# A change to a kernel

A Trainium2 kernel in Tile. Each change is traced through the code before it is run; then its result is given, and at the end why.

## The reference

~~~python
import math
import jax, jax.numpy as jnp
from jax import lax
import numpy as np
D_MODEL = 1024
BATCH = 1
SEQ = 1024
DEPTH = 1
HEAD_DIM = 64
MIX_WIDTH = D_MODEL
A_HEADS = (MIX_WIDTH // 2) // HEAD_DIM
A_KV_HEADS = 2
A_GROUP = A_HEADS // A_KV_HEADS
B_HEADS = (MIX_WIDTH // 2) // HEAD_DIM
WINDOW = 128
BLOCK = 128
D_FF = 4 * D_MODEL
EPS = 1e-6
A_Q_W = A_HEADS * HEAD_DIM
A_KV_W = A_KV_HEADS * HEAD_DIM
B_W = B_HEADS * HEAD_DIM
IN_SPLITS = tuple(np.cumsum([A_Q_W, A_KV_W, A_KV_W, B_W, B_W, B_W]).tolist())
IN_WIDTH = A_Q_W + 2 * A_KV_W + 3 * B_W + B_HEADS
kernel_name = "hybrid_swa_sinks_fox_sqrelu"
def rmsnorm(x, g):
    x32 = x.astype(jnp.float32)
    y = x32 * lax.rsqrt(jnp.mean(x32 * x32, axis=-1, keepdims=True) + EPS)
    return (y * g.astype(jnp.float32)).astype(x.dtype)
def alibi_slopes(n):
    return jnp.exp2(-(8.0 / n) * (jnp.arange(n, dtype=jnp.float32) + 1.0))
def swa_sinks_attention(q, k, v, sinks):
    b, s, _, d = q.shape
    nb = s // BLOCK
    scale = 1.0 / math.sqrt(d)
    qb = q.reshape(b, nb, BLOCK, A_KV_HEADS, A_GROUP, d)
    pad = ((0, 0), (BLOCK, 0), (0, 0), (0, 0))
    kp = jnp.pad(k, pad).reshape(b, nb + 1, BLOCK, A_KV_HEADS, d)
    vp = jnp.pad(v, pad).reshape(b, nb + 1, BLOCK, A_KV_HEADS, d)
    kb = jnp.concatenate([kp[:, :-1], kp[:, 1:]], axis=2)
    vb = jnp.concatenate([vp[:, :-1], vp[:, 1:]], axis=2)
    scores = jnp.einsum('bnqkgd,bnskd->bnkgqs', qb, kb).astype(jnp.float32) * scale
    qpos = BLOCK + jnp.arange(BLOCK)
    kpos = jnp.arange(2 * BLOCK)
    dist = qpos[:, None] - kpos[None, :]
    band = (dist >= 0) & (dist < WINDOW)
    first_pad = (jnp.arange(nb) == 0)[:, None, None] & (kpos < BLOCK)[None, None, :]
    valid = band[None] & ~first_pad
    slopes = alibi_slopes(A_HEADS).reshape(A_KV_HEADS, A_GROUP)
    alibi = -slopes[:, :, None, None] * dist.astype(jnp.float32)[None, None]
    scores = scores + alibi[None, None]
    scores = jnp.where(valid[None, :, None, None], scores, -jnp.inf)
    sink = sinks.astype(jnp.float32).reshape(1, 1, A_KV_HEADS, A_GROUP, 1, 1)
    m = jnp.maximum(jnp.max(scores, axis=-1, keepdims=True), sink)
    p = jnp.exp(scores - m)
    denom = jnp.sum(p, axis=-1, keepdims=True) + jnp.exp(sink - m)
    p = (p / denom).astype(v.dtype)
    out = jnp.einsum('bnkgqs,bnskd->bnqkgd', p, vb)
    return out.reshape(b, s, A_HEADS, d)
def forgetting_attention(q, k, v, log_f):
    b, s, h, d = q.shape
    nb = s // BLOCK
    scale = 1.0 / math.sqrt(d)
    c = jnp.cumsum(log_f, axis=1)
    c_keys = jnp.transpose(c, (0, 2, 1))
    qb = jnp.moveaxis(q.reshape(b, nb, BLOCK, h, d), 1, 0)
    cb = jnp.moveaxis(c.reshape(b, nb, BLOCK, h), 1, 0)
    kpos = jnp.arange(s)
    def block_step(args):
        qi, ci, i = args
        sc = jnp.einsum('bqhd,bshd->bhqs', qi, k).astype(jnp.float32) * scale
        bias = jnp.transpose(ci, (0, 2, 1))[..., None] - c_keys[:, :, None, :]
        qpos = i * BLOCK + jnp.arange(BLOCK)
        causal = kpos[None, :] <= qpos[:, None]
        sc = jnp.where(causal[None, None], sc + bias, -jnp.inf)
        p = jax.nn.softmax(sc, axis=-1).astype(v.dtype)
        return jnp.einsum('bhqs,bshd->bqhd', p, v)
    out = lax.map(block_step, (qb, cb, jnp.arange(nb)))
    return jnp.moveaxis(out, 0, 1).reshape(b, s, h, d)
def setup_inputs(seed: int = 0) -> dict:
    key = jax.random.key(seed)
    ks = jax.random.split(key, 14)
    f32 = jnp.float32
    x = jax.random.normal(ks[0], (BATCH, SEQ, D_MODEL), f32)
    attn_norm_g = 1.0 + 0.02 * jax.random.normal(ks[1], (D_MODEL,), f32)
    w_in = jax.random.normal(ks[2], (D_MODEL, IN_WIDTH), f32) * D_MODEL ** -0.5
    b_forget = 2.0 + 0.5 * jax.random.normal(ks[3], (B_HEADS,), f32)
    q_norm_a = 1.0 + 0.02 * jax.random.normal(ks[4], (HEAD_DIM,), f32)
    k_norm_a = 1.0 + 0.02 * jax.random.normal(ks[5], (HEAD_DIM,), f32)
    sink_logits = 0.5 * jax.random.normal(ks[6], (A_HEADS,), f32)
    q_norm_b = 1.0 + 0.02 * jax.random.normal(ks[7], (HEAD_DIM,), f32)
    k_norm_b = 1.0 + 0.02 * jax.random.normal(ks[8], (HEAD_DIM,), f32)
    w_out = jax.random.normal(ks[9], (MIX_WIDTH, D_MODEL), f32) * MIX_WIDTH ** -0.5
    mlp_norm_g = 1.0 + 0.02 * jax.random.normal(ks[10], (D_MODEL,), f32)
    w_up = jax.random.normal(ks[11], (D_MODEL, D_FF), f32) * D_MODEL ** -0.5
    w_down = jax.random.normal(ks[12], (D_FF, D_MODEL), f32) * D_FF ** -0.5
    return {"x": x, "attn_norm_g": attn_norm_g, "w_in": w_in, "b_forget": b_forget,
            "q_norm_a": q_norm_a, "k_norm_a": k_norm_a, "sink_logits": sink_logits,
            "q_norm_b": q_norm_b, "k_norm_b": k_norm_b, "w_out": w_out,
            "mlp_norm_g": mlp_norm_g, "w_up": w_up, "w_down": w_down}
def reference(x, attn_norm_g, w_in, b_forget, q_norm_a, k_norm_a, sink_logits,
              q_norm_b, k_norm_b, w_out, mlp_norm_g, w_up, w_down):
    b, s, _ = x.shape
    for _layer in range(DEPTH):
        xn = rmsnorm(x, attn_norm_g)
        proj = jnp.einsum('bsd,de->bse', xn, w_in)
        qa, ka, va, qb, kb, vb, f_logit = jnp.split(proj, IN_SPLITS, axis=-1)
        qa = rmsnorm(qa.reshape(b, s, A_HEADS, HEAD_DIM), q_norm_a)
        ka = rmsnorm(ka.reshape(b, s, A_KV_HEADS, HEAD_DIM), k_norm_a)
        va = va.reshape(b, s, A_KV_HEADS, HEAD_DIM)
        out_a = swa_sinks_attention(qa, ka, va, sink_logits)
        qb = rmsnorm(qb.reshape(b, s, B_HEADS, HEAD_DIM), q_norm_b)
        kb = rmsnorm(kb.reshape(b, s, B_HEADS, HEAD_DIM), k_norm_b)
        vb = vb.reshape(b, s, B_HEADS, HEAD_DIM)
        log_f = jax.nn.log_sigmoid(f_logit.astype(jnp.float32) + b_forget.astype(jnp.float32))
        out_b = forgetting_attention(qb, kb, vb, log_f)
        mixed = jnp.concatenate([out_a.reshape(b, s, A_Q_W), out_b.reshape(b, s, B_W)], axis=-1)
        x = x + jnp.einsum('bse,ed->bsd', mixed, w_out)
        hn = rmsnorm(x, mlp_norm_g)
        hid = jnp.square(jax.nn.relu(jnp.einsum('bsd,df->bsf', hn, w_up)))
        x = x + jnp.einsum('bsf,fd->bsd', hid, w_down)
    return x
_drawn_inputs = setup_inputs
def setup_inputs(seed=0):
    import zlib
    import numpy as np
    out = dict(_drawn_inputs(seed))
    spreads = {}
    factors = {'attn_norm_g': 4.898,
     'q_norm_a': 8.0,
     'k_norm_a': 8.0,
     'q_norm_b': 8.0,
     'k_norm_b': 8.0,
     'mlp_norm_g': 8.97,
     'sink_logits': 8.0}
    for name, (base, spread) in spreads.items():
        noise = np.random.default_rng([zlib.crc32(name.encode()), seed]).standard_normal(out[name].shape)
        drawn = base * np.exp(spread * noise) if base else spread * noise
        out[name] = __import__('jax').numpy.asarray(drawn.astype(out[name].dtype))
    for name, factor in factors.items():
        out[name] = (out[name] * factor).astype(out[name].dtype)
    return out
~~~

## The kernel

This version passes the check below. Parts that the changes do not touch are left out, as marked.

~~~python
import math
from contextlib import ExitStack, nullcontext
import concourse.bass as bass
import concourse.tile as tile
from concourse import mybir
from concourse._compat import with_exitstack
F32 = mybir.dt.float32
F32R = mybir.dt.float32r
BF16 = mybir.dt.bfloat16
AF = mybir.ActivationFunctionType
ALU = mybir.AluOpType
AX = mybir.AxisListType
PSUM = bass.MemoryType.PSUM
P = 128
D = 1024
S = 1024
KT = D // P
NT = S // P
HD = 64
NH = 8
FF = 4096
NF = FF // P
NJ = NF // 2
EPS = 1e-6
WN = 392
WL = 416
NW = 7
NWARM = 7
HPO = 8000
HPA = 5000
NU = 4
NS = 4
DEPTH = 2
LAST_CS = (slice(0, 256), slice(256, 512))
LAST = (6, 7, 0, 1, 2, 3, 4, 5)
ORDER_B = (0, 2, 1, 3)
ORDER_END = (1, 3, 0, 2)
PACE = (
# ... lines 39 to 44 left out
SPLITS = ((0, 4), (0, 7), (1, 1), (1, 4), (1, 6), (2, 5), (3, 3))
BIG = 1e30
@with_exitstack
def hybrid_layer(
    ctx: ExitStack,
    tc: tile.TileContext,
    xT: bass.AP,
    x: bass.AP,
    vecs: bass.AP,
    w_a0: bass.AP,
    w_a1: bass.AP,
    w_b: bass.AP,
    w_o: bass.AP,
    w_u: bass.AP,
    w_d: bass.AP,
    yT: bass.AP,
):
    nc = tc.nc
    def mm(out, lhsT, rhs, start, stop):
        return nc.tensor.matmul(out, lhsT, rhs, start=start, stop=stop)
    def split(hi, lo, src, hi_eng, lo_eng):
        if hi_eng is nc.scalar:
            hi_eng.copy(hi, src)
        else:
            hi_eng.tensor_copy(hi, src)
        return lo_eng.tensor_tensor(out=lo, in0=src, in1=hi.bitcast(F32), op=ALU.subtract)
    def rsqrt(pool, out, t, shape, tag):
        r0 = pool.tile(shape, F32, tag=tag + "r0", name="r0")
        u = pool.tile(shape, F32, tag=tag + "u", name="u")
        nc.scalar.activation(r0, t, AF.Ln)
        nc.scalar.activation(r0, r0, AF.Exp, scale=-0.5)
        nc.vector.tensor_tensor(out=u, in0=r0, in1=r0, op=ALU.mult)
        nc.vector.tensor_tensor(out=u, in0=u, in1=t, op=ALU.mult)
        nc.vector.tensor_scalar(
            out=u, in0=u, scalar1=-0.5, scalar2=1.5, op0=ALU.mult, op1=ALU.add
        )
        nc.vector.tensor_tensor(out=out, in0=r0, in1=u, op=ALU.mult)
    cp = ctx.enter_context(tc.tile_pool(name="cp", bufs=1))
    ident = cp.tile([P, P], F32, name="ident")
    nc.gpsimd.memset(ident, 0.0)
    nc.gpsimd.affine_select(
        out=ident, in_=ident, pattern=[[-1, P]], compare_op=ALU.not_equal,
        fill=1.0, base=0, channel_multiplier=1,
    )
    ones1 = cp.tile([P, 1], F32, name="ones1")
    nc.vector.memset(ones1, 1.0)
    vt = cp.tile([P, 68], F32, name="vt")
# ... lines 92 to 94 left out
    nsnk = cp.tile([P, NH], F32, name="nsnk")
    gqk = cp.tile([P, 2], F32, name="gqk")
    def small_vectors():
        nc.vector.tensor_scalar_mul(nsnk, snk, -1.0)
        for i in range(2):
            nc.vector.tensor_tensor(
                out=gqk[:, i : i + 1], in0=vec[:, 2 * i : 2 * i + 1],
                in1=vec[:, 2 * i + 1 : 2 * i + 2], op=ALU.mult,
            )
        nc.vector.tensor_scalar_mul(gqk, gqk, -0.25 / math.sqrt(HD))
    rstd = cp.tile([P, NT], F32, name="rstd")
    ep2 = cp.tile([P, NT], F32, name="ep2")
    rqk = cp.tile([P, NT, 6], F32, name="rqk")
# ... lines 108 to 114 left out
    nm_a, dn_a = (cp.tile([P, NH, NT], F32, name=name) for name in ("nm_a", "dn_a"))
    dn_b = [cp.tile([P, 2, NT], F32, name=f"dn_b{i}") for i in range(2)]
    o = {"zl": ctx.enter_context(
        tc.tile_pool(name="zl", bufs=1, side="left", reuse_waits="tile")
    )}
    def slot(tag, name, shape, dt=F32, pool=None):
        pool = o[pool or ("zx" if tag == "w6" else "zw" if tag[0] == "w" else "zl")]
        return pool.tile([P] + shape, dt, tag=tag, name=name, bufs=1)
    X = [
# ... lines 124 to 126 left out
    def x_part(j, k, rows):
        c, r0 = divmod(rows.start, 512)
        return X[c][k // 2][:, j, k % 2, r0 : r0 + rows.stop - rows.start]
    st_in = ExitStack()
    wp = st_in.enter_context(tc.tile_pool(name="wp", bufs=1, side="left"))
    at = ExitStack()
    ap1 = at.enter_context(tc.tile_pool(name="ap1", bufs=1, side="right"))
    ap2 = at.enter_context(tc.tile_pool(name="ap2", bufs=1, side="right"))
    ap3 = at.enter_context(tc.tile_pool(name="ap3", bufs=1, side="right"))
    qk_t = lambda name: ap1.tile([P, NT, 384], F32, tag="qk", name=name, bufs=2)
    def w_tiles(n):
        w = wp.tile([P, 2 * WL], F32R, tag="w", name="w", bufs=8)
        wr = wp.tile([P, WN], F32, tag="wr", name="wr", bufs=3)
        lo = 384 if n == 384 else 400
        return wr, w[:, :n], w[:, lo : lo + n]
    st0 = ExitStack()
    ps0 = st0.enter_context(tc.tile_pool(name="ps0", bufs=1, space=PSUM))
    qps = [ps0.tile([P, 512], F32, name=f"qps{t}") for t in range(NT)]
    warm = ap2.tile([P, 512], BF16, tag="u", name="warm", bufs=NU)
    nc.vector.memset(warm, 0.0)
    for _ in range(NWARM):
        mm(qps[7], warm[:, :P], warm, True, True)
    halves = [slice(c * 512, (c + 1) * 512) for c in range(2)]
    for k in range(KT):
        xr = ap2.tile([P, S], F32, tag="s", name="xr", bufs=NS)
        wr, wh, wl = w_tiles(384)
        ga = wr[:, 384:385]
        pieces = (slice(0, 256), slice(256, 512), halves[1]) if k == 0 else halves
        if k == 0:
            nc.sync.dma_start(wr[:, :385], w_a0[:, k, :])
        for i, cs in enumerate(pieces):
            eng = nc.scalar if k == 0 and i == 0 else nc.sync
            eng.dma_start(xr[:, cs], xT[k * P : (k + 1) * P, cs])
            if k and i == 0:
                nc.sync.dma_start(wr[:, :385], w_a0[:, k, :])
        if k == 0:
            nc.scalar.preload_act_table_set("natural_log_exp_and_others")
        if k == 2:
            nc.scalar.dma_start(vt[:, :28], vecs)
        split(wh, wl, wr[:, :384], nc.vector, nc.gpsimd if k else nc.vector)
        for cs in pieces:
            hi, lo = (x_part(j, k, cs) for j in range(2))
            nc.scalar.activation(hi, xr[:, cs], AF.Copy, scale=ga)
            last_x = nc.vector.scalar_tensor_tensor(
                out=lo, in0=xr[:, cs], scalar=ga,
                in1=hi.bitcast(F32), op0=ALU.mult, op1=ALU.subtract,
            )
        if k == 2:
            small_vectors()
        passes = ((0, wh), (0, wl), (1, wh))
        order = (
            [(t, j) for j in range(3) for t in range(NT)] if k == 0
            else [(t, j) for t in (range(NT) if k < KT - 1 else LAST) for j in range(3)]
        )
        for t, j in order:
            part_, w_ = passes[j]
            mm(
                qps[t][:, :384], x_part(part_, k, slice(t * P, (t + 1) * P)), w_,
                k == 0 and j == 0, k == KT - 1 and j == 2,
            )
    q0 = qk_t("q0")
    for t in LAST:
        eng = (nc.vector.tensor_copy, nc.scalar.copy)[t % 2]
        eng(q0[:, t, :], qps[t][:, :384])
    st0.close()
    psa = ExitStack()
    pa = psa.enter_context(tc.tile_pool(name="pa", bufs=1, space=PSUM, reuse_waits="tile"))
    psd = ExitStack()
    pd = psd.enter_context(tc.tile_pool(name="pd", bufs=2, space=PSUM, reuse_waits="tile"))
    copied, squared = [], []
    def load_w(src, n):
        his, los = [], []
        for k in range(KT):
            wr, wh, wl = w_tiles(n)
            nc.sync.dma_start(wr[:, :n], src[:, k, :])
            with ExitStack() as behind:
                for ins in (copied[-1], squared[-1]) if copied and k > 2 else ():
                    behind.enter_context(tc.issue_after(ins))
                behind.enter_context(tc.high_priority(offset=HPO))
                split(wh, wl, wr[:, :n], nc.scalar, nc.gpsimd)
            his.append(wh)
            los.append(wl)
        return his, los
    middle = []
    def proj(w, n, t):
        his, los = w
        ps = pd.tile([P, 512], F32, tag="pd", name="ps")
        tsl = slice(t * P, (t + 1) * P)
        for k in range(KT):
            hi, lo = (x_part(j, k, tsl) for j in range(2))
            mm(ps[:, :n], hi, his[k], k == 0, False)
            mm(ps[:, :n], hi, los[k], False, False)
            pe = mm(ps[:, :n], lo, his[k], False, k == KT - 1)
            if k == KT // 2:
                middle.append(pe.ins)
        return ps
    def qknorm(x, nh, tlo, thi, r=None):
        n = thi - tlo
        w = nh * HD
        ss, r0, u = (
            ap3.tile([P, 16], F32, tag=tag, name=tag, bufs=2)[:, : n * nh]
            for tag in ("ss", "sr0", "su")
        )
        m = n // 2
        for i in range(2):
            sq = ap2.tile([P, 512], F32, tag="sq", name="sq", bufs=1)[:, : m * w]
            xv = x[:, tlo + i * m : tlo + (i + 1) * m, :w]
            square = nc.gpsimd.tensor_tensor(
                out=sq.rearrange("p (t c) -> p t c", t=m), in0=xv, in1=xv, op=ALU.mult
            )
            if i == 0:
                squared.append(square.ins)
            nc.vector.tensor_reduce(
                out=ss[:, i * m * nh : (i + 1) * m * nh],
                in_=sq.rearrange("p (g d) -> p g d", d=HD), axis=AX.X, op=ALU.add,
            )
        th = lambda a: a.rearrange("p (t h) -> p t h", h=nh)
        nc.vector.scalar_tensor_tensor(
            out=th(ss), in0=th(ss), scalar=1.0 / HD,
            in1=ep2[:, tlo:thi].unsqueeze(2).to_broadcast([P, n, nh]),
            op0=ALU.mult, op1=ALU.add,
        )
        nc.scalar.activation(r0, ss, AF.Ln)
        nc.scalar.activation(r0, r0, AF.Exp, scale=-0.5)
        nc.vector.tensor_tensor(out=u, in0=r0, in1=r0, op=ALU.mult)
        nc.vector.tensor_tensor(out=u, in0=u, in1=ss, op=ALU.mult)
        na = nh + (2 if r is not None else 0)
        if r is None:
            rv = ap3.tile([P, 16], F32, tag="r", name="r", bufs=2)[:, : n * nh]
# ... lines 256 to 258 left out
        nc.vector.scalar_tensor_tensor(
            out=rv[:, :, :nh], in0=th(u), scalar=3.0, in1=th(r0),
            op0=ALU.subtract, op1=ALU.mult,
        )
        for t in range(n):
            xt = x[:, tlo + t, : na * HD].rearrange("p (h d) -> p h d", d=HD)
            nc.gpsimd.tensor_tensor(
                out=xt, in0=xt, in1=rv[:, t].unsqueeze(2).to_broadcast([P, na, HD]), op=ALU.mult
            )
    def split_v(src, name):
        v = ap1.tile([P, NT, P], F32R, tag="v", name=name, bufs=2)
        nc.vector.tensor_copy(v[:, :, :HD], src)
        nc.gpsimd.tensor_tensor(
            out=v[:, :, HD:], in0=src, in1=v[:, :, :HD].bitcast(F32), op=ALU.subtract
        )
        return v
    def q_split(hi, lo, src, gain):
        nc.scalar.activation(hi, src, AF.Copy, scale=gain)
        nc.vector.scalar_tensor_tensor(
            out=lo, in0=src, scalar=gain, in1=hi.bitcast(F32), op0=ALU.mult, op1=ALU.subtract
        )
    def turn(x, col, w, c, name):
        pt = pa.tile([P, 512], F32, tag="tr", name=name, bufs=3)
        for j in range(4):
            nc.tensor.transpose(
                pt[:w, j * P : (j + 1) * P], x[:, 4 * c + j, col : col + w], ident
            )
        return pt
    marks = []
    def paced():
        return tc.issue_after(marks[-1]) if marks else nullcontext()
    qa, va = {}, []
    rows_of = [slice(h * HD, (h + 1) * HD) for h in range(2)]
    def tiles_q_a(g, c):
        for j in range(2):
            qa[g, j, c] = ap2.tile([P, 2, 512], F32R, tag="q1", name=f"q1a{g}{j}", bufs=4)
    def make_q_a(g, c, j):
        x, col = (((q0, 0), (q3, 0)), ((q3, P), (q3, 2 * P)))[g][j]
        q1 = qa[g, j, c]
        pt = turn(x, col, P, c, "ptq")
        for h in range(2):
            r, ro = rows_of[h], rows_of[1 - h]
            q_split(q1[r, h, :], q1[ro, h, :], pt[r, :], gqk[r, 0:1])
    def make_q_b(x, p):
        q1 = [ap2.tile([P, S], F32R, tag="q1", name=f"q1b{p}{h}", bufs=4) for h in range(2)]
        for c in range(2):
            cs = slice(c * 512, (c + 1) * 512)
            pt = turn(x, 0, P, c, "ptq")
            for h in range(2):
                r, ro = rows_of[h], rows_of[1 - h]
                q_split(q1[h][r, cs], q1[h][ro, cs], pt[r, :], gqk[r, 1:2])
        return q1
    k2_of = [ap2.tile([P, S], F32R, name=f"k2z{i}") for i in range(2)]
    def k_split(k1, i, src, cs, both):
        r, ro = rows_of[i], rows_of[1 - i]
        nc.scalar.copy(k1[r, cs], src)
        nc.scalar.copy(k1[ro, cs], src)
        for rr in (r, ro) if both else (r,):
            nc.vector.tensor_tensor(
                out=k2_of[i][rr, cs], in0=src, in1=k1[r, cs].bitcast(F32), op=ALU.subtract
            )
    k1a = {}
    def make_k_a(x, col, c):
        cs = slice(c * 512, (c + 1) * 512)
        pt = turn(x, col, P, c, "ptk")
        for g in range(2):
            if c == 0:
                k1a[g] = ap2.tile([P, S], F32R, tag="k1", name=f"k1a{g}", bufs=2)
            k_split(k1a[g], g, pt[rows_of[g], :], cs, True)
    def make_k_b(x, col, p, h):
        k1 = ap2.tile([P, S], F32R, tag="k1", name=f"k1b{p}{h}", bufs=2)
        if p == 0:
            nc.gpsimd.memset(k2_of[h][rows_of[1 - h], :].bitcast(F32), 0.0)
        for c in range(2):
            cs = slice(c * 512, (c + 1) * 512)
            pt = turn(x, col + h * HD, HD, c, "ptk")
            k_split(k1, h, pt[:HD, :], cs, False)
        return k1
    def evict_pt(pt, cols):
        hi = ap2.tile([P, 512], F32R, tag="pth", name="pth", bufs=3)
        lo = ap2.tile([P, 512], F32R, tag="ptl", name="ptl", bufs=3)
        nc.scalar.copy(hi[:, cols], pt[:, cols])
        nc.vector.tensor_tensor(
            out=lo[:, cols], in0=pt[:, cols], in1=hi[:, cols].bitcast(F32), op=ALU.subtract
        )
        return hi, lo
    wa1 = load_w(w_a1, 392)
    rt = cp.tile([P, NT], F32, name="rt")
    for t in range(NT):
        xq = ap2.tile([P, S], F32, tag="s", name="xq", bufs=NS)
        nc.sync.dma_start(xq, x[t * P : (t + 1) * P, :])
        nc.scalar.activation(xq, xq, AF.Square, accum_out=rt[:, t : t + 1])
    nc.vector.tensor_scalar(
        out=rt, in0=rt, scalar1=1.0 / D, scalar2=EPS, op0=ALU.mult, op1=ALU.add
    )
    rsqrt(cp, rstd, rt, [P, NT], "rx")
    nc.vector.tensor_scalar_mul(ep2, rt, EPS)
    nc.vector.tensor_copy(rqk[:, :, 4:], rstd.unsqueeze(2).to_broadcast([P, NT, 2]))
    q3 = qk_t("q3")
    z = ap2.tile([P, NH, NT], F32, tag="zes", name="z", bufs=1)
    for t in range(0, NT, 4):
        qknorm(q0, 4, t, t + 4, rqk)
    ab = [ap2.tile([P, 4, 256], F32, tag="bias", name=f"ab{g}", bufs=2) for g in range(2)]
    dist = ap2.tile([P, 256], F32, tag="mt", name="dist", bufs=2)
    nc.gpsimd.iota(
        dist, pattern=[[-1, 256]], base=P, channel_multiplier=1,
        allow_small_or_imprecise_dtypes=True,
    )
    nc.gpsimd.affine_select(
        out=dist, in_=dist, pattern=[[-1, 256]], compare_op=ALU.is_ge, fill=BIG,
        base=P, channel_multiplier=1,
    )
    nc.gpsimd.affine_select(
        out=dist, in_=dist, pattern=[[1, 256]], compare_op=ALU.is_ge, fill=BIG,
        base=-1, channel_multiplier=-1,
    )
    with tc.issue_after(last_x.ins):
        for h in range(NH):
            nc.vector.tensor_scalar_mul(ab[h // 4][:, h % 4, :], dist, 2.0 ** -(h + 1))
    before = cp.tile([NH * NT, NH, NT], F32, name="before")
    nc.gpsimd.memset(before, 1.0)
    for pattern, base, sign in (
        ([[NT, NH], [1, NT]], -1, -1),
        ([[-NT, NH], [0, NT]], 0, 1),
        ([[NT, NH], [0, NT]], NT - 1, -1),
    ):
        nc.gpsimd.affine_select(
            out=before, in_=before, pattern=pattern, compare_op=ALU.is_ge, fill=0.0,
            base=base, channel_multiplier=sign,
        )
    def wa1_tile(t):
        with paced():
            ps = proj(wa1, 392, t)
        with tc.high_priority(offset=HPA):
            copied.append(nc.scalar.copy(q3[:, t, :], ps[:, :384]).ins)
            nc.scalar.activation(
                z[:, :, t], ps[:, 384:392], AF.Copy, scale=rstd[:, t : t + 1]
            )
            if t % 2:
                qknorm(q3, 6, t - 1, t + 1)
    def forget_gates():
# ... lines 400 to 403 left out
        zt = ap2.tile([P, 4, NT * NH], F32, tag="sq", name="zt", bufs=1)
        ze, zs, zp = zt[:, 0], zt[:, 1], zt[:, 2]
        nc.vector.scalar_tensor_tensor(out=ze, in0=zf, scalar=-1.0, in1=zf, op0=ALU.mult, op1=ALU.min)
        nc.scalar.activation(ze, ze, AF.Exp)
        nc.vector.tensor_scalar(out=zs, in0=ze, scalar1=2.0, scalar2=None, op0=ALU.add)
        nc.vector.reciprocal(zs, zs)
        nc.vector.tensor_tensor(out=zs, in0=zs, in1=ze, op=ALU.mult)
        nc.vector.tensor_tensor(out=ze, in0=zs, in1=zs, op=ALU.mult)
        nc.vector.tensor_scalar_mul(zp, ze, 2.0 / 17.0)
        for n in (15, 13, 11, 9, 7, 5, 3):
            nc.vector.scalar_tensor_tensor(
                out=zp, in0=zp, scalar=2.0 / n, in1=ze, op0=ALU.add, op1=ALU.mult
            )
        nc.vector.scalar_tensor_tensor(out=zp, in0=zp, scalar=2.0, in1=zs, op0=ALU.add, op1=ALU.mult)
        nc.vector.scalar_tensor_tensor(
            out=zt[:, 3], in0=zf, scalar=0.0, in1=zp,
            op0=ALU.min, op1=ALU.subtract,
        )
        pt = pa.tile([P, 512], F32, tag="tr", name="ptf", bufs=3)
        nc.tensor.transpose(pt[: NH * NT, :P], zt[:, 3], ident)
        cum = ap2.tile([P, 256], F32, tag="mt", name="cum", bufs=2)[: NH * NT, :P]
        nc.vector.tensor_tensor_scan(
            out=cum, data0=ones1[: NH * NT].to_broadcast([NH * NT, P]),
            data1=pt[: NH * NT, :P], initial=0.0, op0=ALU.mult, op1=ALU.add,
        )
        off = pa.tile([P, 512], F32, tag="tr", name="off", bufs=3)
# ... lines 430 to 433 left out
        offs = ap3.tile([NH * NT, 1], F32, name="offs")
# ... lines 435 to 437 left out
        )
        nc.sync.dma_start(c_d.rearrange("h (t q) -> (h t) q", q=P), cum)
    def start_a():
        for c in range(2):
            tiles_q_a(0, c)
        for t in range(2):
            wa1_tile(t)
        for c in range(2):
            wa1_tile(2 + c)
            with tc.issue_after(middle[-1]):
                prep(make_k_a, q0, P, c)
            prep(make_q_a, 0, c, 0)
        for g in range(2):
            va.append(split_v(q0[:, :, 256 + g * HD : 256 + (g + 1) * HD], f"va{g}"))
        prep(make_q_a, 0, 0, 1)
        for t in range(4, NT):
            wa1_tile(t)
        prep(make_q_a, 0, 1, 1)
    def scores_a(g, i):
        lo = 0 if i else P
        kr = slice(max(i - 1, 0) * P, max(i - 1, 0) * P + 256)
        pts = [
            ap2.tile([P, 2, 256], F32, tag=("u", "s")[j], name=f"sa{j}", bufs=(NU, NS)[j])
            for j in range(2)
        ]
        nm, dn = (a[:, 4 * g : 4 * g + 4, i] for a in (nm_a, dn_a))
        for h in range(2):
            sp = pa.tile([P, 2, 256], F32, tag="sc", name="sp", bufs=2)
            for j in range(2):
                qs = qa[g, j, i // 4][:, h, (i % 4) * P : (i % 4 + 1) * P]
                mm(sp[:, j, :], qs, k1a[g][:, kr], True, False)
                pe = mm(sp[:, j, :], qs, k2_of[g][:, kr], False, True)
            for j in range(2):
                hh = 2 * j + h
                n = 256 - lo
                nc.vector.tensor_tensor_reduce(
                    out=pts[j][:, h, lo:], in0=sp[:, j, :n], in1=ab[g][:, hh, lo:],
                    scale=1.0, scalar=nsnk[:, 4 * g + hh : 4 * g + hh + 1],
                    op0=ALU.add, op1=ALU.min, accum_out=nm[:, hh : hh + 1],
                )
        for hh in range(4):
            pr = pts[hh // 2][:, hh % 2, lo:]
            nc.scalar.activation(
                pr, pr, AF.Exp, scale=-1.0, bias=nm[:, hh : hh + 1],
                accum_out=dn[:, hh : hh + 1],
            )
        marks.append(pe.ins)
        return pts
    def mix_a(pts, g, i):
        pv = pa.tile([P, 512], F32, tag="pv", name="pv", bufs=1)
        kbs = ([i - 1] if i else []) + [i]
        for n, kb in enumerate(kbs):
            tp = pa.tile([P, 512], F32, tag="tr", name="tpa", bufs=3)
            c0 = (kb - i + 1) * P
            for hh in range(4):
                nc.tensor.transpose(
                    tp[:, hh * P : (hh + 1) * P], pts[hh // 2][:, hh % 2, c0 : c0 + P], ident
                )
            hi, lo_ = evict_pt(tp, slice(0, 512))
            mm(pv, va[g][:, kb, :], hi, n == 0, False)
            mm(pv, va[g][:, kb, :], lo_, False, n == len(kbs) - 1)
        tmp = ap2.tile([P, 512], F32, tag="mixr", name="tmp", bufs=2)[:HD]
        nc.scalar.copy(tmp, pv[HD:, :])
        mt = ap2.tile([P, 2, P], F32, tag="mt", name="mta", bufs=2)
        hv = lambda a: a.rearrange("p (j h q) -> p h j q", j=2, h=2)
        for h in range(2):
            nc.vector.tensor_tensor(
# ... lines 505 to 509 left out
    def inverse_to(first, dn, n):
        pt = pa.tile([P, 512], F32, tag="tr", name="ptn", bufs=3)
        nc.tensor.transpose(pt[: n * NT, :P], dn.rearrange("p h t -> p (h t)"), ident)
        rd = ap2.tile([P, 256], F32, tag="mt", name="rd", bufs=2)[: NH * NT, :P]
        nc.vector.reciprocal(rd[: n * NT], pt[: n * NT, :P])
        nc.sync.dma_start(
            rd_d[first : first + n].rearrange("h (t q) -> (h t) q", q=P), rd[: n * NT]
        )
    def inverse_a():
        es = ap2.tile([P, NH, NT], F32, tag="zes", name="es", bufs=1)
        nc.vector.tensor_tensor(
            out=es, in0=nm_a, in1=snk.unsqueeze(2).to_broadcast([P, NH, NT]), op=ALU.add
        )
        nc.scalar.activation(es, es, AF.Exp)
        nc.vector.tensor_tensor(out=dn_a, in0=dn_a, in1=es, op=ALU.add)
        inverse_to(0, dn_a, NH)
    def split_mix(e):
        got = {}
        def load():
            for c in range(2):
                cs = slice(c * 512, (c + 1) * 512)
                m, q = got[c] = [
                    ap2.tile([P, 512], dt, tag=n, name=n, bufs=2)
                    for n, dt in (("mixr", F32), ("mixn", F32R))
                ]
                nc.sync.dma_start(m, mix_d[e][:, cs])
                for h in range(2):
                    nc.sync.dma_start(
                        q[rows_of[h], :].bitcast(F32), rd_d[2 * e + h, cs].partition_broadcast(HD)
                    )
        def make(c):
            m, q = got[c]
            lo = ap2.tile([P, 512], F32R, tag="mixs", name="mixs", bufs=1)
            with tc.issue_after(mixed[-1]):
                nc.vector.tensor_tensor(out=m, in0=m, in1=q.bitcast(F32), op=ALU.mult)
            split(q, lo, m, nc.scalar, nc.gpsimd)
            for part_, t in enumerate((q, lo)):
                nc.sync.dma_start(
                    mixs_d[e][part_][:, c * 512 : (c + 1) * 512], t.bitcast(F32)
                )
        return [load, lambda: make(0), lambda: make(1)]
    mixed = []
    def project_b(p):
        got = {}
        def tile_t(t):
            if t == 0:
                got["w"] = load_w(w_b[p], 384)
                qkb[p] = qk_t(f"qkb{p}")
            qk = qkb[p]
            with paced():
                ps = proj(got["w"], 384, t)
            with tc.high_priority(offset=HPO):
                copied.append(nc.scalar.copy(qk[:, t, :], ps[:, :384]).ins)
            if t % 4 == 3:
                with tc.high_priority(offset=HPA):
                    qknorm(qk, 4, t - 3, t + 1, rqk)
        return [lambda t=t: tile_t(t) for t in range(NT)]
    heads = {}
    def prep_q(p):
        heads[p, "q"] = make_q_b(qkb[p], p)
    def prep_k(p, h):
        heads[p, "k1", h] = make_k_b(qkb[p], P, p, h)
        if h == 0:
            load_c(p, 0)
    def load_c(p, h):
        cb = heads[p, "cb", h] = ap2.tile([P, S], F32, tag="bias", name=f"cb{p}{h}", bufs=2)
        nc.sync.dma_start(cb, c_d[2 * p + h].partition_broadcast(P))
    def prep_v(p, h):
        c0 = 256 + h * HD
        heads[p, "v", h] = split_v(qkb[p][:, :, c0 : c0 + HD], f"vb{p}{h}")
    def scores_b(p, qp, h):
        q1, k1, k2, cb = heads[p, "q"][h], heads[p, "k1", h], k2_of[h], heads[p, "cb", h]
        probs = []
        for i in (2 * qp, 2 * qp + 1):
            nk = (i + 1) * P
            pr = ap2.tile(
# ... lines 586 to 588 left out
            nm = ap3.tile([P, 4], F32, tag="nm", name="nmb", bufs=4)
            dn = ap3.tile([P, 4], F32, tag="dn", name="dnb", bufs=4)
            qs = q1[:, i * P : (i + 1) * P]
            for c in range((nk + 511) // 512):
# ... lines 593 to 595 left out
                sp = pa.tile([P, 512], F32, tag="sc", name="spb", bufs=2)
# ... lines 597 to 599 left out
                if (c + 1) * 512 >= nk:
                    cm = ap2.tile([P, 512], F32, tag="cm", name="cm", bufs=1)[:, :n]
# ... lines 602 to 629 left out
    def mix_b(probs, p, qp, h):
        r = slice(h * HD, (h + 1) * HD)
        if not pv_b:
            pv_b.append(pa.tile([P, 512], F32, tag="pv", name="pvb", bufs=1))
        half = (len(mixed) % 2) * 256
        pv = pv_b[0][:, half : half + 256]
        for b in range(qp + 1):
            tp = pa.tile([P, 512], F32, tag="tr", name="tpb", bufs=3)
# ... lines 638 to 657 left out
        mt = ap2.tile([P, 256], F32, tag="mt", name="mtb", bufs=2)
# ... lines 659 to 661 left out
        )
        mixed.append(add.ins)
        ms = slice(qp * 256, (qp + 1) * 256)
        if p < 3:
            nc.sync.dma_start(mix_d[4 + p, r, ms], mt[r, :])
        else:
            last_mix.append(split(mh[7][r, ms], ml[7][r, ms], mt[r, :], nc.scalar, nc.vector))
    qkb = {}
    ended = []
    mh, ml, mixt, last_mix = {}, {}, {}, []
    pend = []
    def prep(f, *a):
        with tc.high_priority(offset=HPA):
            return f(*a)
    def drain(n):
        while len(pend) > n:
            prep(pend.pop(0))
    def unit(score, mix):
        got = prep(score)
        pend.append(lambda: mix(got))
        drain(DEPTH)
    fillers = []
    def fill(rest=False):
        while fillers and (rest or fillers[0][0] <= len(marks)):
            fillers.pop(0)[1]()
    def ahead(p, u):
        if p > 3:
            return
        if u == 4:
            prep(prep_q, p)
        if u == 5:
            prep(prep_k, p, 0)
        if u == 6:
            prep(prep_v, p, 0)
        if u == 7:
            prep(prep_k, p, 1)
    def heads_a(g):
        for i in range(NT):
            unit(lambda: scores_a(g, i), lambda got, i=i: mix_a(got, g, i))
            if g:
                ahead(0, i)
            if (g, i) == (0, 5):
                forget_gates()
            if (g, i) in ((0, 4), (1, 0)):
                tiles_q_a(1, g)
                for j in range(2):
                    prep(make_q_a, 1, g, j)
            fill()
    splitting = []
    def heads_b(p):
        for u in range(8):
            qp, h = (ORDER_END if p == 3 and u > 3 else ORDER_B)[u % 4], u // 4
            unit(lambda: scores_b(p, qp, h), lambda got, qp=qp, h=h: mix_b(got, p, qp, h))
            if u == 1:
                load_c(p, 1)
            if u == DEPTH:
                prep(prep_v, p, 1)
                if p:
                    prep(inverse_to, 6 + 2 * p, dn_b[(p - 1) % 2], 2)
                else:
                    prep(inverse_a)
            for step in [st.pop(0) for st in splitting if st]:
                step()
            if (p, u) in SPLITS:
                splitting.append(split_mix(SPLITS.index((p, u))))
                splitting[-1].pop(0)()
            if (p, u) == (3, 1):
                load_mix(5)
            ahead(p + 1, u)
            fill()
    pda = ExitStack()
    def out_start():
        st_in.close()
        psd.close()
        o["zw"] = ctx.enter_context(
            tc.tile_pool(name="zw", bufs=1, side="left", reuse_waits="tile")
        )
        o["pm0"] = pda.enter_context(
            tc.tile_pool(name="pm0", bufs=1, space=PSUM, reuse_waits="tile")
        )
        mix_tiles(7)
        load_mix(3)
    MIX = {7: "m0", 0: "m1", 1: "m2", 2: "m3", 3: "r1", 4: "r0", 5: "m4", 6: "m1"}
    def mix_tiles(e):
        m = mixt[e] = slot(MIX[e], f"mix{e}", [2, S], F32R)
        mh[e], ml[e] = m[:, 0, :], m[:, 1, :]
    def load_mix(e):
        mix_tiles(e)
        return nc.sync.dma_start(mixt[e].bitcast(F32), mixs_d[e].rearrange("c p s -> p c s"))
    WOS = ("w5", "w0", "w6", "w1", "w5", "w0", "w6")
    nout = [0]
    def out_weights(dt, e0):
        i = nout[0] = nout[0] + 1
        wr = o["zw"].tile([P, 4, P], F32, tag="wor", name="wor", bufs=2)
        nc.sync.dma_start(wr, w_o[dt][:, e0 : e0 + 4, :])
        w = slot(WOS[i - 10] if i > 9 else f"w{i % 2}", "wos", [2, 4, P], F32R)
        split(w[:, 0], w[:, 1], wr, nc.scalar, nc.gpsimd)
        return w[:, 0], w[:, 1]
    first = []
    def first_weights():
        nout[0] += 1
        wr = ap2.tile([P, 4, P], F32, tag="mixr", name="wor", bufs=2)
        nc.sync.dma_start(wr, w_o[0][:, 0:4, :])
        w = slot("m4", "wos", [2, 4, P], F32R)
        split(w[:, 0], w[:, 1], wr, nc.scalar, nc.gpsimd)
        first.append((w[:, 0], w[:, 1]))
    def out_products(ps, w, es):
        wh, wl = w
        for e in es:
            j = e % 4
            for c in range(2):
                cs = slice(c * 512, (c + 1) * 512)
                mm(ps[c], wh[:, j, :], mh[e][:, cs], j == 0, False)
                mm(ps[c], wh[:, j, :], ml[e][:, cs], False, False)
            for c in range(2):
                cs = slice(c * 512, (c + 1) * 512)
                mm(ps[c], wl[:, j, :], mh[e][:, cs], False, j == 3)
    def first_banks():
        return [o["pm0"].tile([P, 512], F32, tag=f"m{c}", name=f"po{c}") for c in range(2)]
    def out_first(dt):
        xt = slot(f"w{2 + dt % 2}", "xt", [S])
        ld = nc.sync.dma_start(xt, xT[dt * P : (dt + 1) * P, :])
        w = out_weights(dt, 0) if dt else first.pop()
        if dt == 2:
            with tc.issue_after(ld.ins):
                load_mix(4)
        ps = first_banks()
        with paced():
            out_products(ps, w, range(4))
        t = slot("w4", "pc", [S])
        for c in range(2):
            cs = slice(c * 512, (c + 1) * 512)
            nc.scalar.copy(t[:, cs], ps[c])
            nc.gpsimd.tensor_tensor(out=xt[:, cs], in0=xt[:, cs], in1=t[:, cs], op=ALU.add)
        nc.sync.dma_start(part_d[dt], xt)
    for p in range(4):
        for t, f in enumerate(project_b(p)):
            fillers.append((PACE[8 * p + t], f))
            if p == 3 and t == 5:
                fillers += [(0, first_weights), (0, lambda: load_mix(0))]
            if p == 3 and t == 6:
                fillers += [(0, lambda: load_mix(1)), (0, lambda: load_mix(2))]
    fillers.append((0, out_start))
    fillers += [(PACE[32 + dt], lambda dt=dt: out_first(dt)) for dt in range(KT)]
    start_a()
    heads_a(0)
    heads_a(1)
    for p in range(4):
        heads_b(p)
    fill(True)
    mix6 = load_mix(6)
    ahead_of = []
    for dt in (0, 4):
        ps = first_banks() if dt == 0 else [
            pa.tile([P, 512], F32, tag="sc", name=f"po{c}", bufs=2) for c in range(2)
        ]
        ahead_of.append((dt, ps, out_weights(dt, 4)))
    def beside(n, mark, *es):
        _, ps, w = ahead_of[n]
        with tc.issue_after(mark):
            out_products(ps, w, es)
    beside(0, marks[-1], 4, 5)
# ... lines 824 to 829 left out
    for dt, ps, w in ahead_of:
        out_products(ps, w, [7])
    at.close()
    o["zx"] = ctx.enter_context(
        tc.tile_pool(name="zx", bufs=1, side="left", reuse_waits="tile")
    )
    o["zr"] = ctx.enter_context(
        tc.tile_pool(name="zr", bufs=1, side="right", reuse_waits="tile")
    )
    UP = (1, 2, 3, 6, 7, 5, 4)
# ... lines 840 to 843 left out
    rr = o["zr"].tile([P, S], F32, name="rr")
    left, right = slice(0, 512), slice(512, 1024)
    part = {}
    def h_split(n, t, src, gain):
        hi, lo = bh[n][:, t, :], bl[n][:, t, :]
        part["cast"] = nc.scalar.activation(hi, src, AF.Copy, scale=gain)
        nc.vector.scalar_tensor_tensor(
            out=lo, in0=src, scalar=gain, in1=hi.bitcast(F32), op0=ALU.mult, op1=ALU.subtract
        )
    def out_finish(dt, ps):
        t, gain = dt % 4, gm[:, dt : dt + 1]
        h = slot(f"w{2 + dt // 4}", "h", [S]) if dt < 7 else rr
        with tc.issue_after(part["load"].ins) if dt == 7 else nullcontext():
            part["load"] = nc.sync.dma_start(h, part_d[dt])
        for c, cs in enumerate((left, right)):
            nc.vector.tensor_tensor(out=h[:, cs], in0=ps[c], in1=h[:, cs], op=ALU.add)
        nc.sync.dma_start(h_d[dt], h)
        if dt < 4:
            h_split(1, t, h[:, left], gain)
            ts = part["t"] = slot("r1", "ts", [4, 512])
            b12 = part["b12"] = slot("w4", "b12", [512])
            part["cast"] = nc.scalar.activation(b12, h[:, right], AF.Copy, scale=gain)
            nc.vector.scalar_tensor_tensor(
                out=ts[:, 0], in0=h[:, left], scalar=gain, in1=b12, op0=ALU.mult, op1=ALU.subtract
            )
            return
# ... lines 870 to 876 left out
        ):
            nc.vector.scalar_tensor_tensor(
                out=ts[:, i], in0=h[:, q], scalar=gain, in1=other, op0=ALU.mult, op1=op
            )
        part["rest"] = lambda: sum_splits(ts, t, ((0, 5), (3, 4)))
        sum_splits(ts, t, ((1, 6), (2, 7)))
        if t < 3:
            part.pop("rest")()
    def sum_splits(ts, t, which):
        for i, n in which:
            split(bh[n][:, t], bl[n][:, t], ts[:, i], nc.scalar, nc.vector)
    raws, up_loads, up_sums = {}, {}, {}
    def up_load(j):
        raws[j] = slot({0: "m3", 1: "m2"}.get(j, f"r{j % 2}"), "wur", [2, KT, P])
        for i in range(2):
            up_loads[j] = nc.sync.dma_start(raws[j][:, i], w_u[j + i * NJ])
    def minus(out, a, b, eng=nc.vector):
        eng.tensor_tensor(out=out, in0=a, in1=b, op=ALU.subtract)
    def plus(out, a, b, eng=nc.vector):
        eng.tensor_tensor(out=out, in0=a, in1=b, op=ALU.add)
    def up_sum(j):
        raw = raws.pop(j)
        s = slot("m5" if j % 2 == 0 else "m4" if j > 1 else "r1", "wus", [4, 4, P])
        a11, a12, a21, a22 = raw[:, 0, :4], raw[:, 0, 4:], raw[:, 1, :4], raw[:, 1, 4:]
        plus(s[:, 0], a21, a22)
        minus(s[:, 1], s[:, 0], a11)
        minus(s[:, 2], a11, a21)
        minus(s[:, 3], a12, s[:, 1])
        return {1: a11, 2: a12, 3: s[:, 3], 4: a22, 5: s[:, 0], 6: s[:, 1], 7: s[:, 2]}
    nw = [0]
    def w_slot(name, shape, dt=F32):
        nw[0] += 1
        return slot(f"w{(1, 5, 0, 6, 3, 4, 2)[(nw[0] - 1) % NW]}", name, shape, dt)
    def up_weights(n, src):
        w = w_slot("wu", [2, 4, P], F32R)
        split(w[:, 0], w[:, 1], src, nc.scalar, nc.vector if n in (2, 6, 5) else nc.gpsimd)
        return w
    with tc.issue_after(mix6.ins):
        up_load(0)
    for dt, ps, w in ahead_of:
        out_finish(dt, ps)
    with tc.issue_after(last_mix[-1].ins):
        up_sums[0] = up_sum(0)
    pda.close()
    psa.close()
    pm = ctx.enter_context(tc.tile_pool(name="pm", bufs=1, space=PSUM, reuse_waits="tile"))
    nbank = [0]
    def bank(name):
        nbank[0] += 1
        return pm.tile([P, 512], F32, tag=f"m{nbank[0] % 8}", name=name, bufs=1)
    casts = []
    for dt in (1, 5, 2, 6, 3, 7):
# ... lines 929 to 932 left out
        if dt == 5:
            with tc.issue_after(part["load"].ins):
                up_load(1)
        casts.append(part["cast"].ins)
        if dt == 3:
            up_ahead = [up_weights(1, up_sums[0][1]), up_weights(1, raws[1][:, 0, :4])]
    def up_products(n, w, ps):
        for k in range(4):
            mm(ps, w[:, 0, k], bh[n][:, k], k == 0, False)
            mm(ps, w[:, 0, k], bl[n][:, k], False, False)
            mm(ps, w[:, 1, k], bh[n][:, k], False, k == 3)
# ... lines 944 to 947 left out
        src = up_sums.pop(0) if j == 0 else up_sum(j)
# ... lines 949 to 981 left out
    def up_end(j, b):
        nc.scalar.activation(b, b, AF.Relu)
        nc.scalar.activation(b, b, AF.Square)
        t = slot("m3", "ht", [4, 512])
        b11, b21, b22, b12 = (b[:, i] for i in range(4))
        minus(t[:, 0], b11, b12)
        plus(t[:, 1], b22, t[:, 0])
        minus(t[:, 2], b22, b12)
        minus(t[:, 3], b21, t[:, 1])
        nc.sync.dma_start(hid_d[0:3, j].rearrange("n p c -> p n c"), b[:, :3])
        nc.sync.dma_start(hid_d[3:7, j].rearrange("n p c -> p n c"), t)
    HID = {1: 0, 2: 1, 3: 2, 5: 3, 6: 4, 7: 5, 4: 6}
    tmp = lambda name, n: o["zr"].tile([P, n], F32, tag="tmp", name=name, bufs=1)
    def square_of(dt):
        for cs in (left, right):
            t = rr[:, cs] if dt == 0 else tmp("sq", 512)
            with tc.issue_after(up_loads[dt + 2].ins):
                nc.sync.dma_start(t, h_d[dt][:, cs])
            nc.scalar.activation(t, t, AF.Square)
            if dt:
                plus(rr[:, cs], rr[:, cs], t)
    def mean_square():
        ones = tmp("ones", P)
        nc.vector.memset(ones, 1.0)
        for c in range(2):
            cs = slice(c * 512, (c + 1) * 512)
            pr = bank("pms")
            mm(pr, ones, rr[:, cs], True, True)
            nc.vector.tensor_scalar(
                out=rr[:, cs], in0=pr, scalar1=1.0 / D, scalar2=EPS, op0=ALU.mult, op1=ALU.add
            )
            nc.vector.reciprocal(rr[:, cs], rr[:, cs])
    G = 4
    NG = NJ // G
    PHASES = (
# ... lines 1017 to 1021 left out
    STEPS = [(f, g) for f in range(len(PHASES)) for g in range(NG)]
    SETS = (("r0", "m0"), ("r1", "m4"), ("m1", "m2"))
    FIRST = (("r0", "m0"), ("c10", "c11"), ("r1", "m4"), ("c12", "c13"))
    NC = 10
# ... lines 1026 to 1028 left out
    def queue(out, in_):
        with tc.issue_after(queued[-1].ins) if queued else nullcontext():
            queued.append(nc.sync.dma_start(out, in_))
    def down_slots(i):
        for name in PHASES[STEPS[i][0]][1]:
            blocks[i, name] = slot(f"c{ncs[0] % NC}", "wd" + name, [G, 512], F32, "zr")
            ncs[0] += 1
    def down_load(i, name, js):
        n, m = int(name[1]) - 1, int(name[2]) - 1
        r0 = (STEPS[i][1] * G + m * NJ) * P
        queue(
            blocks[i, name][:, js],
            w_d[r0 + js.start * P : r0 + js.stop * P, n * 512 : (n + 1) * 512].rearrange(
                "(j p) d -> p j d", p=P
            ),
        )
    def down_set():
        i = nset[0]
        nset[0] += 1
        return [
            slot(tag, name, [2, 2, 512], F32R, "zr" if tag[0] == "c" else None)
            for tag, name in zip(FIRST[i] if i < len(FIRST) else SETS[i % 3], ("hx", "wx"))
        ]
# ... lines 1052 to 1106 left out
    def sum_of(name, i):
        t = sums[name] = slot(f"c{NC + i}", name, [4, 512], F32, "zr")
        return t
    def h_add(c, dt, cs):
        nset[1] += 1
        h = slot(*(("m3", "hy", [4, 512]), ("m5", "hy", [4, 512]))[nset[1] % 2])
        nc.sync.dma_start(h, h_d[dt : dt + 4, :, cs].rearrange("t p s -> p t s"))
        r = rr[:, cs].unsqueeze(1).to_broadcast([P, 2, 512])
        for d in (slice(0, 2), slice(2, 4)):
            nc.vector.tensor_tensor(out=c[:, d], in0=c[:, d], in1=r, op=ALU.mult)
            plus(c[:, d], c[:, d], h[:, d])
    def h_sum(c, dt, cs):
        h_add(c, dt, cs)
        nc.sync.dma_start(
            yT[dt * P : (dt + 4) * P, cs].rearrange("(t p) s -> p t s", p=P), c
        )
# ... lines 1123 to 1169 left out
_INS = ["xT", "x", "vecs", "w_a0", "w_a1", "w_b", "w_o", "w_u", "w_d"]
# ... lines 1171 to 1202 left out
def kernel(**inputs):
# ... lines 1204 to 1211 left out
    for name in _INS:
        a = laid[name]
        arrays[f"in_{name}_dram"] = a
        args.append(
            nc.dram_tensor(f"in_{name}_dram", a.shape, mybir.dt.from_np(a.dtype), kind="ExternalInput").ap()
        )
    args.append(nc.dram_tensor("out_0_dram", (D, S), F32, kind="ExternalOutput").ap())
# ... lines 1219 to 1224 left out
~~~

## The check

Each version is built for the chip and then run in the instruction-level simulator with its race detector on. The run must end, and the outputs must be finite and agree with the reference within bounds. A version can fail by a data race, a semaphore race, a deadlock, NaN or inf, wrong values, a read of memory that it has not written, or a refusal by the build. The simulator fills memory that was never written with NaN and refuses most reads of bytes that still belong to an earlier tile. Tile gives a tile its slot at its first write; tiles of one tag take their slots in the order in which the code first writes them, while other ready work may be reordered; a deadlock over slots is found when the kernel is built.

## Change 1, to the kernel above

~~~diff
--- before.py
+++ after.py
@@ -62,11 +62,10 @@
     nc = tc.nc
     def mm(out, lhsT, rhs, start, stop):
         return nc.tensor.matmul(out, lhsT, rhs, start=start, stop=stop)
+    split_casts = []
     def split(hi, lo, src, hi_eng, lo_eng):
-        if hi_eng is nc.scalar:
-            hi_eng.copy(hi, src)
-        else:
-            hi_eng.tensor_copy(hi, src)
+        cast = (hi_eng.copy if hi_eng is nc.scalar else hi_eng.tensor_copy)(hi, src)
+        split_casts[:] = [cast.ins]
         return lo_eng.tensor_tensor(out=lo, in0=src, in1=hi.bitcast(F32), op=ALU.subtract)
     def rsqrt(pool, out, t, shape, tag):
         r0 = pool.tile(shape, F32, tag=tag + "r0", name="r0")
@@ -184,16 +183,7 @@
                 qps[t][:, :384], x_part(part_, k, slice(t * P, (t + 1) * P)), w_,
                 k == 0 and j == 0, k == KT - 1 and j == 2,
             )
-    q0 = qk_t("q0")
-    for t in LAST:
-        eng = (nc.vector.tensor_copy, nc.scalar.copy)[t % 2]
-        eng(q0[:, t, :], qps[t][:, :384])
-    st0.close()
-    psa = ExitStack()
-    pa = psa.enter_context(tc.tile_pool(name="pa", bufs=1, space=PSUM, reuse_waits="tile"))
-    psd = ExitStack()
-    pd = psd.enter_context(tc.tile_pool(name="pd", bufs=2, space=PSUM, reuse_waits="tile"))
-    copied, squared = [], []
+    copied, squared, split_of = [], [], []
     def load_w(src, n):
         his, los = [], []
         for k in range(KT):
@@ -203,10 +193,23 @@
                 for ins in (copied[-1], squared[-1]) if copied and k > 2 else ():
                     behind.enter_context(tc.issue_after(ins))
                 behind.enter_context(tc.high_priority(offset=HPO))
-                split(wh, wl, wr[:, :n], nc.scalar, nc.gpsimd)
+                low = split(wh, wl, wr[:, :n], nc.scalar, nc.gpsimd)
+            split_of[:] = [split_casts[0], low.ins]
             his.append(wh)
             los.append(wl)
         return his, los
+    wa1 = load_w(w_a1, 392)
+    last_a1 = list(split_of)
+    q0 = qk_t("q0")
+    for t in LAST:
+        eng = (nc.vector.tensor_copy, nc.scalar.copy)[t % 2]
+        with tc.issue_after(last_a1[0]) if t in (1, 3, 5) else nullcontext():
+            eng(q0[:, t, :], qps[t][:, :384])
+    st0.close()
+    psa = ExitStack()
+    pa = psa.enter_context(tc.tile_pool(name="pa", bufs=1, space=PSUM, reuse_waits="tile"))
+    psd = ExitStack()
+    pd = psd.enter_context(tc.tile_pool(name="pd", bufs=2, space=PSUM, reuse_waits="tile"))
     middle = []
     def proj(w, n, t):
         his, los = w
@@ -231,9 +234,10 @@
         for i in range(2):
             sq = ap2.tile([P, 512], F32, tag="sq", name="sq", bufs=1)[:, : m * w]
             xv = x[:, tlo + i * m : tlo + (i + 1) * m, :w]
-            square = nc.gpsimd.tensor_tensor(
-                out=sq.rearrange("p (t c) -> p t c", t=m), in0=xv, in1=xv, op=ALU.mult
-            )
+            with tc.issue_after(last_a1[1]) if not squared else nullcontext():
+                square = nc.gpsimd.tensor_tensor(
+                    out=sq.rearrange("p (t c) -> p t c", t=m), in0=xv, in1=xv, op=ALU.mult
+                )
             if i == 0:
                 squared.append(square.ins)
             nc.vector.tensor_reduce(
@@ -342,7 +346,6 @@
             out=lo[:, cols], in0=pt[:, cols], in1=hi[:, cols].bitcast(F32), op=ALU.subtract
         )
         return hi, lo
-    wa1 = load_w(w_a1, 392)
     rt = cp.tile([P, NT], F32, name="rt")
     for t in range(NT):
         xq = ap2.tile([P, S], F32, tag="s", name="xq", bufs=NS)
@@ -450,7 +453,7 @@
         for g in range(2):
             va.append(split_v(q0[:, :, 256 + g * HD : 256 + (g + 1) * HD], f"va{g}"))
         prep(make_q_a, 0, 0, 1)
-        for t in range(4, NT):
+        for t in range(4, NT - 1):
             wa1_tile(t)
         prep(make_q_a, 0, 1, 1)
     def scores_a(g, i):
@@ -794,6 +797,7 @@
             nc.scalar.copy(t[:, cs], ps[c])
             nc.gpsimd.tensor_tensor(out=xt[:, cs], in0=xt[:, cs], in1=t[:, cs], op=ALU.add)
         nc.sync.dma_start(part_d[dt], xt)
+    fillers.append((1, lambda: wa1_tile(NT - 1)))
     for p in range(4):
         for t, f in enumerate(project_b(p)):
             fillers.append((PACE[8 * p + t], f))
~~~

### Trace

**Step 1. Hunks in order.**
- `split`: the high cast's instruction is recorded in `split_casts`. The arithmetic is unchanged.
- After phase 0: `q0 = qk_t("q0")`, the copies out of `qps`, `st0.close()`, and the `pa` and `pd` pools move below `load_w`. A new list `split_of` appears.
- `load_w`: the low subtract is named `low`, and `split_of` receives the cast and the subtract.
- `wa1 = load_w(w_a1, 392)` now comes before the `q0` copies. `last_a1` snapshots `split_of`. Copies with t in (1, 3, 5) get an edge from `last_a1[0]`.
- `qknorm`: the very first square gets an edge from `last_a1[1]`.
- The old `wa1` line is deleted.
- `start_a`: the last loop becomes `range(4, NT - 1)`.
- A filler `(1, lambda: wa1_tile(NT - 1))` goes to the head of `fillers`. It touches `q3[:, 7, :]`, `z[:, :, 7]`, and `qknorm(q3, 6, 6, 8)`.

**Step 2. `split`.** The callable is `nc.scalar.copy` or `tensor_copy`, with the same operands `(hi, src)`. The `lo` subtract still reads `hi.bitcast(F32)`, and the return value is still the subtract. `split_casts` is created before any call. In `load_w` the values are set after each `split`, so after k = 7 `split_of` is [ACT cast of k=7, Pool subtract of k=7]. `list(split_of)` copies it, so later `load_w` calls do not alter `last_a1`. Closed.

**Step 3. Moved `load_w`: can its slots cycle?** Tag `w` has 8 buffers, and phase 0 takes 8 tiles (k = 0..7). `wa1` tile k therefore reuses the slot of `w_a0` tile k, freed after that tile's phase-0 matmuls. Those write `qps`, and need nothing from the `q0` copies. Tag `wr` has 3 buffers, and each is freed by its two split reads; phase 0's `wr` also carries `ga`, read by the x casts, which do not depend on `wa1`. `copied` is empty, so `if copied and k > 2` gives no edges and `squared[-1]` is not evaluated. No cycle is found here.

**Step 4. Copies with the new edge.** For t = 1, 3, 5 the selected engine is `nc.scalar.copy` (t % 2 = 1), and `last_a1[0]` is also an ACT instruction. The k=7 cast waits on phase-0 matmuls of k = 7 and on a DMA. `LAST` is (6, 7, 0, 1, ...), and t = 7 on ACT carries no edge. `st0.close()` releases the banks after the copies; `pa` and `pd` then reuse them. The chain is matmuls, then cast, then copies, then pools, with nothing returning to the cast. It closes.

**Step 5. First square.** `qknorm(q0, 4, 0, 4, rqk)` is the first call; at i = 0 `squared` is empty, so the Pool square follows the Pool subtract of k = 7. At i = 1 `squared` has one entry and there is no edge. The subtract needs only its cast and its `wr`. Closed. The omitted lines of `qknorm` are not involved in this edge.

**Step 6. The shortened loop in `start_a`: who writes row 7 of `q3` before it is read?** Run by hand:
- t = 0, 1: `wa1_tile` writes `q3[:, 0]` and `q3[:, 1]`, and at t = 1 runs `qknorm(q3, 6, 0, 2)`.
- c = 0 and 1: `wa1_tile(2)` and `wa1_tile(3)`, then `make_k_a` and `make_q_a(0, c, 0)`, both from `q0`.
- `prep(make_q_a, 0, 0, 1)`: `(q3, 0)`, rows 0..3, all written.
- t = 4, 5, 6: `q3[:, 4..6]` written. At t = 5, rows 4 and 5 are normalised. At t = 6, `if t % 2` is false, so row 6 stays raw.
- Row 7 is not written here.

The next line, kept from the earlier version, is `prep(make_q_a, 0, 1, 1)`.

**Step 7. What that call reads.** With g = 0, c = 1, j = 1 the lookup `(((q0, 0), (q3, 0)), ...)[0][1]` yields `(q3, 0)`. `turn(x, 0, P, 1, "ptq")` runs `nc.tensor.transpose(pt[:w, j * P : (j + 1) * P], x[:, 4 * c + j, col : col + w], ident)` for j = 0..3, hence rows 4, 5, 6 and 7 of `q3`, columns 0..127. Row 7 is `q3[:, 7, 0:128]`.

The only writer of that range is `copied.append(nc.scalar.copy(q3[:, t, :], ps[:, :384]).ins)` with t = 7, plus the in-place multiply of `qknorm(q3, 6, 6, 8)`. Both are now in the filler.

**Step 8. When does the filler run?** `fillers` is filled before `start_a()`, but popped only in `fill()`, whose first call is inside `heads_a(0)` after the first `unit`. There `marks` has length 1, so the head entry (threshold 1) is popped. That is after `start_a()` has returned, so the code writes the transpose of row 7 before the copy into row 7. Dependencies follow the written order: the later copy becomes a write that must follow that read. `high_priority` in `prep` cannot reverse this. In addition `paced()` puts the filler's matmuls behind `marks[-1]`.

Could the read deadlock instead? `q3` already has its slot from the copy of row 0, and the transpose depends on earlier writes only, so it simply executes.

**Step 9. What lies in those bytes?** Tag `qk` has 2 buffers: `q0` takes one and `q3` the other, and `qkb0` comes later. `ap1` is the first pool opened on the right side, and no earlier tile is shown there. So `q3[:, 7, :]` has never been written when it is read, and the simulator holds NaN there. TensorE takes it as an operand and the result goes to PSUM columns 384..511 of `ptq`. `q_split` then carries it into `qa[0, 1, 1]`, read by `scores_a(0, 4)` to `scores_a(0, 7)`. Row 6 is also read un-normalised, which alone would give wrong values.

**Step 10. Other readers of the moved tile.** `forget_gates()` runs at (g, i) = (0, 5), and `make_q_a(1, g, j)` at (0, 4) and (1, 0). All come after the filler at (0, 0), so `z[:, :, 7]` and row 7 are ready for them. `project_b(0)`'s `load_w` is behind the new filler in the list, so `wa1` is read for t = 7 before its `w` slots are taken. `copied[-1]` and `squared[-1]` then refer to already traced instructions. These close; the omitted `PACE` values cannot move an entry ahead of the list head.

**Step 11. Weighing.** The reordering of the weight load and the four edges hold up. The shortened loop does not: `make_q_a(0, 1, 1)` will read `q3[:, 7, 0:128]` before any instruction has written it, on every schedule, because the write follows in the code. NaN downstream and the un-normalised row 6 are consequences of or later than this read. The expected first failure is a read of never-written memory.

Verdict before the run: it reads memory that it has not written, or goes out of bounds (chance of passing: 3 in 100).

### Result

The version produced NaN or inf.

~~~text
NonfiniteError: ptq_889 has 8192 nan elements, 25%
~~~

## Trying a fix

Steps 7 to 9 found it. The transpose of row 7 of `q3` fills columns 384..511 of `ptq`; `q_split` reads 64 rows of 512, so 64 × 128 = 8192 of 32768 elements are NaN, the message's 25%. `make_q_a(0, 1, 1)` must follow `wa1_tile(NT - 1)`.

~~~diff
--- before.py
+++ after.py
@@ -456,5 +456,4 @@
         for t in range(4, NT - 1):
             wa1_tile(t)
-        prep(make_q_a, 0, 1, 1)
     def scores_a(g, i):
         lo = 0 if i else P
@@ -799,4 +798,5 @@
         nc.sync.dma_start(part_d[dt], xt)
     fillers.append((1, lambda: wa1_tile(NT - 1)))
+    fillers.append((1, lambda: prep(make_q_a, 0, 1, 1)))
     for p in range(4):
         for t, f in enumerate(project_b(p)):
~~~

Both entries run in the first `fill()`: rows 6 and 7 are copied and normalised, then turned. `scores_a(0, 4)` comes later, and tag `q1` keeps its order of four first writes ahead of `tiles_q_a(1, 0)`. The new risk is a wait cycle over `tr` or `pd` slots, since tile 7 follows `marks[-1]`; that mark belongs to `scores_a(0, 0)`, which needs neither. A second fault hidden by the NaN remains possible. Chance of passing: 88 in 100.

The patched version passed the check.

The run confirms the new order under the simulator; the patched version was not run on a chip. The patch cures the fault and gives up only the early making of `qa[0, 1, 1]`, now behind `scores_a(0, 0)`. By the code, any place after the filler and before `scores_a(0, 4)` puts the read behind its writers; only the place shown was run. "which needs neither" is false: `scores_a(0, 0)` needs earlier `tr` and `pd` tiles, though not tile 7's. Row 6 is copied in `start_a`; only its normalising waits for `fill()`.

## Why change 1 failed

The deciding rule is that Tile takes dependencies in the order of the code: a read written ahead of a write of the same bytes gets the old bytes, and priority cannot reverse that. In the starting kernel `range(4, NT)` put both the copy and `qknorm(q3, 6, 6, 8)` ahead of the call.

The second fault, row 6, follows the same rule: a read written ahead of an in-place update gets the value before it. A chip would transpose whatever the bytes of row 7 hold, and row 6 un-normalised (not run).

The trace in hindsight. The forecast was right that the version fails and about the cause, but its verdict named the wrong kind of failure: the check reported NaN, not a read of unwritten memory. Step 11's "The expected first failure is a read of never-written memory" names the faulty event but not what stopped the run: the stop came afterwards, on the NaN carried into PSUM, whose path step 9 had described. Step 11 also calls the un-normalised row 6 a consequence of that read or later than it; it is a separate fault, and its transpose (j = 2) is written before that of row 7 (j = 3). Steps 6 to 8 decided it.

The second fault is gone in the patched version, since `qknorm(q3, 6, 6, 8)` precedes the moved call. That version keeps the moved weight load and its edges, which supports steps 3 to 5 in the simulator. Step 10 touched the left-out `PACE` values without resting on them.

To carry over. When a loop's last trip is moved into a deferred queue, list every call left behind that reads what this trip writes, here row `4 * c + j` = 7, or what its paired work updates, here row 6 through the `if t % 2` normalisation. Check that each comes, in the order of the code as it runs, after the queue has run the trip: either queued behind it or called after that point, as `forget_gates()` is.
